# A change to a kernel

A Trainium2 kernel in Tile. Each change is traced through the code before it is run; then its result is given, and at the end why.

## The inputs

From the reference program:

~~~python
D_MODEL = 1024
BATCH = 1
SEQ = 512
DEPTH = 1
GRID_W = 64
CTX_LEN = 256
N_HEADS = 8
N_KV_HEADS = 2
HEAD_DIM = 128
ATTN_DIM = N_HEADS * HEAD_DIM
KV_DIM = N_KV_HEADS * HEAD_DIM
Q_BLOCK = 128
ROPE_THETA = 10000.0
ROPE_AXIS_DIM = HEAD_DIM // 2
SSM_DIM = 512
SSM_GROUP = 16
N_SSM_GROUPS = SSM_DIM // SSM_GROUP
SSM_STATE = 64
N_DIRECTIONS = 2
DT_MIN = 1e-3
DT_MAX = 1e-1
N_BRANCHES = 2
Q_END = ATTN_DIM
K_END = Q_END + KV_DIM
V_END = K_END + KV_DIM
U_END = V_END + SSM_DIM
D_IN = U_END + N_BRANCHES * D_MODEL
D_FF = 2816
CONV_W = 3
N_MOD = 6
EPS = 1e-6
kernel_name = 'hybrid_s5_gqa_convffn_dit_prefix'
~~~

The reference program's inputs, by name, type and shape:

~~~text
x: float32 [1, 512, 1024]
c: float32 [1, 1024]
ctx: float32 [1, 256, 1024]
c_ctx: float32 [1024]
w_mod: float32 [1, 1024, 6144]
b_mod: float32 [1, 6144]
norm1_w: float32 [1, 1024]
norm2_w: float32 [1, 1024]
w_in: float32 [1, 1024, 4096]
q_norm_w: float32 [1, 128]
k_norm_w: float32 [1, 128]
w_attn_br: float32 [1, 1024, 1024]
ssm_lambda_re: float32 [1, 2, 32, 64]
ssm_lambda_im: float32 [1, 2, 32, 64]
ssm_log_dt: float32 [1, 2, 32]
ssm_b_re: float32 [1, 2, 32, 64, 16]
ssm_b_im: float32 [1, 2, 32, 64, 16]
ssm_c_re: float32 [1, 2, 32, 16, 64]
ssm_c_im: float32 [1, 2, 32, 16, 64]
ssm_d: float32 [1, 512]
w_glu: float32 [1, 512, 2048]
w_out: float32 [1, 1024, 1024]
w_up: float32 [1, 1024, 5632]
conv_w: float32 [1, 3, 5632]
conv_b: float32 [1, 5632]
w_down: float32 [1, 2816, 1024]
final_norm_w: float32 [1024]
~~~

## The kernel

This version passes the check below.

~~~python
import math
from contextlib import ExitStack
import concourse.bass as bass
import concourse.tile as tile
from concourse import mybir
from concourse._compat import with_exitstack
from concourse.tile_scheduler import get_on_chip_tiles_written_by_instruction
F32 = mybir.dt.float32
F32R = mybir.dt.float32r
I32 = mybir.dt.int32
AF = mybir.ActivationFunctionType
OP = mybir.AluOpType
AX = mybir.AxisListType
D = 1024
KT = 8
L = 512
LC = 256
HEADS = 8
KVH = 2
HD = 128
REP = HEADS // KVH
NKEY = LC + L
NJ = 22
EPS = 1e-6
WR = 3
LOADS = "xxwcw"
WU_V = ()
DISC_V = 0
CADD = 0
PSA = ()
PSG = ()
GSG = ()
GAG = ()
BLK_IN = 1
BLK_OUT = 2
NGS = 8
MODJ = 3
PO2 = 2
PO3 = 0
PAB2 = 2
CBH = 0
CBV = 0
TA = (8, 8)
XN_V = (8, 8)
WAB_V = ()
WO_V = (1, 3, 5, 7)
MODS_ATT = [[0], [1], [2], [3], [], [], [], []]
MODS_MRG = [[4], [5], [], [], [], [], [], []]
NP = 7
NPT = 2
QN = 1
NGA = 8
FILL = [[("glu", 2 * i), ("glu", 2 * i + 1)] for i in range(4)] + [[]] * 4
K_ORDER = (0, 1, 2, 3, 4, 5, 6, 7)
MAGIC = 12582912.0
TWO_PI = 2.0 * math.pi
TWO_PI_LO = 6.283185005187988
PI_LO = 3.1415925025939941
C1 = 6.28125
C2 = 0.0019350051879882812
C3 = TWO_PI - C1 - C2
PV_BMOD, PV_N1, PV_N2, PV_FN = 0, 48, 56, 64
PV_QK, PV_C, PV_CW, PV_CB = 72, 74, 90, 222
PV_N = 266
CS_ID, CS_KA, CS_KB = 0, 128, 128 + 104
CS_E = 128 + 104 + 128
CS_N = CS_E + 32
SEC = 208
@with_exitstack
def hybrid_layer_kernel(ctx: ExitStack, tc: tile.TileContext, io, out):
    nc = tc.nc
    V, A, G, T, S = nc.vector, nc.scalar, nc.gpsimd, nc.tensor, nc.sync
    sb = ctx.enter_context(tc.tile_pool(name="sb", bufs=1))
    phase = ExitStack()
    scr = phase.enter_context(tc.tile_pool(name="ssm", bufs=1))
    def tz(shape, tag, bufs=1, dt=F32):
        return tl(shape, tag, bufs, dt, scr)
    pp = ctx.enter_context(tc.tile_pool(name="pp", bufs=1, space=bass.MemoryType.PSUM))
    def tl(shape, tag, bufs=1, dt=F32, pool=None):
        return (pool or sb).tile([128] + list(shape), dt, tag=tag, name=tag, bufs=bufs)
    def t2(n=512):
        return tl([n], "tg", 4)
    SLOTS = {"x8": 2, "h8": 4, "c8": 2, "y8": 1, "w8": 2, "g12": 2, "k12": 1}
    def k8(tag, shape, dt=F32):
        return tl(shape, tag, SLOTS[tag], dt)
    def rows(tag, dt=F32R, alloc=k8):
        t = [alloc(tag, [4, 512], dt) for _ in range(2)]
        return [t[i // 4][:, i % 4] for i in range(8)]
    def bank(name="ps", tag="a"):
        return pp.tile([128, 512], F32, tag=tag, name=name, bufs=2)
    acts = {"load": None, "run": []}
    def nosync(ins, prev):
        tc.add_manual_dep(ins, prev.name, mybir.DependencyInfo(mybir.DependencyClass.NoSync, mybir.DependencyReason.DATA),
                          reason="order")
    def table(name):
        i = A.preload_act_table_set(name).ins
        for p in acts["run"]:
            nosync(i, p)
        acts["load"], acts["run"] = i, [i]
    def act(*a, **k):
        i = A.activation(*a, **k).ins
        nosync(i, acts["load"])
        acts["run"].append(i)
    def bank2(name="ps2"):
        return pp.tile([128, 2, 512], F32, tag="s", name=name, bufs=2)
    def f(x):
        return x.bitcast(F32)
    last = [None]
    def mm(ps, l, r, start, stop):
        last[0] = T.matmul(ps, l, r, start=start, stop=stop).ins
    def mm3(ps, l, r, start, stop):
        mm(ps, l[0], r[0], start, False)
        mm(ps, l[1], r[0], False, False)
        mm(ps, l[0], r[1], False, stop)
    def split(src, hi, lo, eng=V):
        A.copy(hi, src)
        eng.tensor_tensor(lo, src, f(hi), op=OP.subtract)
    def weight(src, shape, eng=G, to=None):
        h, l = to or (tl(shape, "wh", 2, F32R), tl(shape, "wl", 2, F32R))
        n, c = (shape[0], shape[1]) if len(shape) > 1 else (1, shape[0])
        step = max(1, 512 // c)
        for i in range(0, n, step):
            m = min(step, n - i)
            pieces = (src, h, l) if len(shape) == 1 else (src[:, i:i + m], h[:, i:i + m], l[:, i:i + m])
            r = tl([m, c] if len(shape) > 1 else [c], "wr", WR)
            S.dma_start(r, pieces[0])
            split(r, pieces[1], pieces[2], eng)
        return h, l
    def ap_of(base, dims, part=None):
        return bass.AP(tensor=base.tensor, offset=base.offset, ap=[base.ap[0]] + dims)
    def in_order():
        seen, last = set(), {}
        for i in list(nc.cur_bb.bb.instructions):
            for t in get_on_chip_tiles_written_by_instruction(i):
                if t.name in seen:
                    continue
                seen.add(t.name)
                p = last.get(t.tag)
                if p is not None and p.name != i.name:
                    nosync(i, p)
                last[t.tag] = i
    pv = tl([PV_N], "pv")
    S.dma_start(pv, io["pv"])
    sp = tz([96], "sp")
    S.dma_start(sp, io["sp"])
    sd = tl([4], "sd")
    cst = tl([CS_N], "cst")
    S.dma_start(cst, io["cst"])
    ident = cst[:, CS_ID:CS_ID + 128]
    ones = tl([128], "ones")
    G.memset(ones, 1.0)
    cc = tl([8], "cc")
    for i, val in enumerate([EPS, 0.5 * math.pi, MAGIC, 1.0, 0.0, 0.0, 1.0]):
        G.memset(cc[:, i:i + 1], val)
    eps, half_pi, magic, pick = cc[:, 0:1], cc[:, 1:2], cc[:, 2:3], cc[:, 3:7]
    wms = {}
    def load_wm():
        k = len(wms)
        if k < KT:
            wms[k] = k8("w8" if k & 2 else "g12", [KT, 256])
            S.dma_start(wms[k], io["wmA"][k])
    x = [None] * 8
    cx = k8("y8", [KT, LC])
    i = 0
    for what in LOADS:
        if what == "x":
            xt = k8("x8", [4, L])
            S.dma_start(xt, io["x"][:, 4 * i:4 * i + 4])
            x[4 * i:4 * i + 4] = [xt[:, j] for j in range(4)]
            i += 1
        elif what == "c":
            S.dma_start(cx, io["ctx"])
            S.dma_start(sd, io["sd"])
        else:
            load_wm()
    table("natural_log_exp_and_others")
    cs = tl([16], "cs")
    cin = pv[:, PV_C:PV_C + 16]
    act(cs, cin, AF.Exp, scale=-1.0)
    V.tensor_scalar(cs, cs, 1.0, None, op0=OP.add)
    V.reciprocal(cs, cs)
    V.tensor_tensor(cs, cs, cin, op=OP.mult)
    def sum_squares(acc, src, i, last, ps):
        if i == 0:
            A.activation(acc, src, AF.Square)
            return
        sq = t2(acc.shape[1])
        A.activation(sq, src, AF.Square)
        if i < last:
            (V if acc.shape[1] == 512 or CADD else G).tensor_tensor(acc, acc, sq, op=OP.add)
        else:
            mm(ps, ones, acc, True, False)
            mm(ps, ones, sq, False, True)
    def rstd_of(ps, n, dst, scale, b):
        act(dst, ps, AF.Ln, scale=scale, bias=b)
        act(dst, dst, AF.Exp, scale=-0.5)
    def rstd_first(src, n):
        ps = bank("n1", "b")[:, :n]
        acc = tz([n], "ts", 2)
        for k in range(KT):
            sum_squares(acc, src(k), k, KT - 1, ps)
        rs = tz([n], "st", 2)
        rstd_of(ps, n, rs, 1.0 / D, eps)
        return rs
    rs_x = rstd_first(lambda k: x[k], L)
    rs_c = rstd_first(lambda k: cx[:, k], LC)
    sc1b = tl([8], "sc1b")
    V.tensor_scalar(sc1b, pv[:, PV_BMOD + 8:PV_BMOD + 16], 1.0, None, op0=OP.add)
    am = tl([KT, 2], "am")
    shm = tl([KT, 2], "shm")
    hh, hl = rows("h8"), rows("h8")
    ch, cl = k8("c8", [KT, LC], F32R), k8("c8", [KT, LC], F32R)
    csp = tz([KT, 32], "tp", 2)
    G.memset(csp, 0.0)
    V.tensor_copy(csp[:, :, 0:2], cs.rearrange("p (j m) -> p j m", m=2))
    turned = []
    def mod1(k):
        ps = bank("mod")
        for j in range(KT):
            c = 32 * (j % 4)
            i = T.matmul(ps[c:c + 32, 0:256], csp[:, j], wms[k][:, j], start=j < 4, stop=j >= 4, tile_position=(0, c)).ins
            if j == (MODJ if k > 1 else 0) and turned:
                nosync(i, turned.pop())
        row = tz([256], "gt", 2)
        V.tensor_copy(row, ps[:, 0:256])
        for v in range(2):
            i = T.matmul(ps[:, 256 + 2 * v:258 + 2 * v], row[:, 128 * v:128 * v + 128], cst[:, CS_E:CS_E + 2],
                         start=True, stop=True).ins
        turned.append(i)
        finish(k, ps[:, 256:258], ps[:, 258:260])
    def finish(k, sh, sc):
        V.scalar_tensor_tensor(am[:, k], sc, sc1b[:, k:k + 1],
                               pv[:, PV_N1 + k:PV_N1 + k + 1].to_broadcast([128, 2]), op0=OP.add, op1=OP.mult)
        V.tensor_scalar(shm[:, k], sh, pv[:, PV_BMOD + k:PV_BMOD + k + 1], None, op0=OP.add)
    ul = [bank2("ul") for _ in range(2)]
    uc = [bank("uc", "b") for _ in range(2)]
    for n, k in enumerate(K_ORDER):
        wh, wl = weight(io["wu"][k], [512], V if n in WU_V else G)
        load_wm()
        load_wm()
        mod1(k)
        for src, rs, size, hi, lo, m in ((x[k], rs_x, L, hh[k], hl[k], 0), (cx[:, k], rs_c, LC, ch[:, k], cl[:, k], 1)):
            (V if n < XN_V[m] else G).tensor_tensor(src, src, rs, op=OP.mult)
            A.activation(hi, src, AF.Identity, scale=am[:, k, m:m + 1], bias=shm[:, k, m:m + 1])
            if n < TA[m]:
                A.activation(src, src, AF.Identity, scale=am[:, k, m:m + 1], bias=shm[:, k, m:m + 1])
            else:
                V.tensor_scalar(src, src, am[:, k, m:m + 1], shm[:, k, m:m + 1], op0=OP.mult, op1=OP.add)
            V.tensor_tensor(lo, src, f(hi), op=OP.subtract)
        for s in range(4):
            sl = slice(128 * s, 128 * s + 128)
            w = (wh[:, sl], wl[:, sl])
            mm3(ul[s // 2][:, s % 2], w, (hh[k], hl[k]), n == 0, n == KT - 1)
            mm3(uc[s // 2][:, 256 * (s % 2):256 * (s % 2) + 256], w, (ch[:, k], cl[:, k]),
                n == 0 and s % 2 == 0, n == KT - 1 and s % 2 == 1)
    u = tl([16, 192], "k12")
    dram = ctx.enter_context(tc.tile_pool(name="dram", bufs=1, space=bass.MemoryType.DRAM))
    for s in range(4):
        us = tz([4, 192], "p", 2)
        A.copy(us[:, :, 0:64], uc[s // 2][:, 256 * (s % 2):256 * (s % 2) + 256].rearrange("p (t c) -> p t c", t=4))
        A.copy(us[:, :, 64:192], ul[s // 2][:, s % 2].rearrange("p (c t) -> p t c", t=4))
        ud = dram.tile([128, 4, 192], F32, tag="ud", name="ud", bufs=4)
        S.dma_start(ud, us)
        for t in range(4):
            S.dma_start(u[32 * t:32 * t + 32, 4 * s:4 * s + 4], ud[:, t].rearrange("(k p) c -> p k c", k=4))
    zt = tz([20, 32], "tab", 2)
    zn = []
    def sm(name):
        zn.append(name)
        return zt[:, len(zn) - 1]
    def tt(o, a, b, op, eng=V):
        eng.tensor_tensor(o, a, b, op=op)
    lr, li, ld = sp[:, 0:32], sp[:, 32:64], sp[:, 64:96]
    dtt, ldt, mag, rho, ang = sm("dt"), sm("ldt"), sm("mag"), ld, sm("ang")
    act(dtt, ld, AF.Exp)
    tt(ldt, lr, dtt, OP.mult)
    act(mag, ldt, AF.Exp)
    act(rho, ldt, AF.Exp, scale=4.0)
    tt(ang, li, dtt, OP.mult)
    def wrap(a, r, n):
        V.tensor_scalar(n, a, 1.0 / TWO_PI, MAGIC, op0=OP.mult, op1=OP.add)
        V.tensor_scalar(n, n, MAGIC, None, op0=OP.subtract)
        V.scalar_tensor_tensor(r, n, -C1, a, op0=OP.mult, op1=OP.add)
        V.scalar_tensor_tensor(r, n, -C2, r, op0=OP.mult, op1=OP.add)
        V.scalar_tensor_tensor(r, n, -C3, r, op0=OP.mult, op1=OP.add)
    z1, z2, ang4 = sm("n"), sm("n2"), sm("a4")
    r1, r4 = sm("r1"), sm("r4")
    wrap(ang, r1, z1)
    V.tensor_scalar(r1, r1, PI_LO, -PI_LO, op0=OP.min, op1=OP.max)
    V.tensor_scalar(ang4, ang, 4.0, None, op0=OP.mult)
    wrap(ang4, r4, z2)
    fr, fhi, flo = sm("fr"), sm("fhi"), sm("flo")
    V.tensor_scalar(fr, r4, 1.0 / TWO_PI, None, op0=OP.mult)
    V.tensor_scalar(fhi, fr, 192.0, None, op0=OP.add)
    V.tensor_scalar(fhi, fhi, 192.0, None, op0=OP.subtract)
    tt(flo, fr, fhi, OP.subtract)
    table("silu_and_others")
    sn, co, ab = sm("sn"), sm("co"), sm("ab")
    act(sn, r1, AF.Sin)
    A.activation(ab, r1, AF.Abs)
    act(co, ab, AF.Sin, scale=-1.0, bias=half_pi)
    hs = tz([5, 2, 32], "hs")
    ws = tz([4, 2, 32], "ws")
    tt(hs[:, 1, 0], mag, co, OP.mult)
    tt(hs[:, 1, 1], mag, sn, OP.mult)
    c1, c2 = sm("c1"), sm("c2")
    DE = V if DISC_V else G
    def cmul(o, a, b):
        tt(c1, a[:, 0], b[:, 0], OP.mult, DE)
        tt(c2, a[:, 1], b[:, 1], OP.mult, DE)
        tt(o[:, 0], c1, c2, OP.subtract, DE)
        tt(c1, a[:, 0], b[:, 1], OP.mult, DE)
        tt(c2, a[:, 1], b[:, 0], OP.mult, DE)
        tt(o[:, 1], c1, c2, OP.add, DE)
    cmul(hs[:, 2], hs[:, 1], hs[:, 1])
    cmul(hs[:, 3], hs[:, 2], hs[:, 1])
    cmul(hs[:, 4], hs[:, 2], hs[:, 2])
    den, nr = sm("den"), sm("nr")
    tt(c1, lr, lr, OP.mult, DE)
    tt(c2, li, li, OP.mult, DE)
    tt(den, c1, c2, OP.add, DE)
    V.reciprocal(den, den)
    V.tensor_scalar(nr, hs[:, 1, 0], 1.0, None, op0=OP.subtract)
    ni = hs[:, 1, 1]
    tt(c1, nr, lr, OP.mult, DE)
    tt(c2, ni, li, OP.mult, DE)
    tt(c1, c1, c2, OP.add, DE)
    tt(ws[:, 0, 0], c1, den, OP.mult, DE)
    tt(c1, ni, lr, OP.mult, DE)
    tt(c2, nr, li, OP.mult, DE)
    tt(c1, c1, c2, OP.subtract, DE)
    tt(ws[:, 0, 1], c1, den, OP.mult, DE)
    for e in range(1, 4):
        cmul(ws[:, e], ws[:, 0], hs[:, e])
    ka = cst[:, CS_KA:CS_KA + 104].rearrange("p (c a) -> p c a", c=8)
    kb = cst[:, CS_KB:CS_KB + 128].rearrange("p (c a) -> p c a", c=8)
    wa, wb = tz([32, 13], "wa"), tz([32, 16], "wb")
    for s in range(4):
        for kk, w, n in ((ka, wa, 13), (kb, wb, 16)):
            fh = fhi[:, 8 * s:8 * s + 8, None].to_broadcast([128, 8, n])
            fl = flo[:, 8 * s:8 * s + 8, None].to_broadcast([128, 8, n])
            o = w[:, 8 * s:8 * s + 8]
            ta, tq = tz([8, n], "pw1"), tz([8, n], "pw2")
            tt(ta, kk, fh, OP.mult, G)
            V.tensor_scalar(tq, ta, MAGIC, None, op0=OP.add)
            V.tensor_scalar(tq, tq, MAGIC, None, op0=OP.subtract)
            tt(ta, ta, tq, OP.subtract, G)
            tt(tq, kk, fl, OP.mult, G)
            tt(o, ta, tq, OP.add, G)
    wpads, hpads = ([k8(t, [2, 2, 4, 128]) for t in ("w8", "x8")] for _ in range(2))
    for t in wpads + hpads:
        G.memset(t, 0.0)
    y = k8("y8", [4, 512])
    blocks, tabs = {}, {}
    def padded(src, scal, cols, pad, slot):
        sre = scal[:, 0, cols]
        sim = scal[:, 1, cols]
        p1, p2 = tz([2, 8, 16], "pw1"), tz([2, 8, 16], "pw2")
        for p, sc_ in ((p1, sre), (p2, sim)):
            tt(p, src, sc_[:, None, :, None].to_broadcast([128, 2, 8, 16]), OP.mult, G)
        s0, s1 = slot
        for g in range(2):
            pa = slice(64 * g, 64 * g + 64)
            for ri in range(2):
                b0 = pad[pa, ri, 0, 0, s0 * 32 + g * 16:]
                o = ap_of(b0, [[512 + (s1 - s0) * 32, 2], [128, 4], [1, 16]])
                a_, b_ = p1[pa, ri], p2[pa, 1 - ri]
                tt(o, a_.rearrange("p (d k) q -> p d k q", d=2), b_.rearrange("p (d k) q -> p d k q", d=2),
                   OP.add if ri else OP.subtract)
    def s5_in(s):
        cols = slice(8 * s, 8 * s + 8)
        bb, cb_, cp = tz([2, 8, 16], "bb"), tz([2, 8, 16], "cb"), tz([2, 8, 32], "cp")
        S.dma_start(bb, io["sb"][s])
        S.dma_start(cb_, io["sc"][s])
        S.dma_start(cp, io["scp"][s])
        for e in range(4):
            padded(bb, ws[:, e], cols, wpads[s % 2], (3 - e, e))
        cn = tz([8, 32], "pw1")
        V.tensor_scalar(cn, cp[:, 1], -1.0, None, op0=OP.mult)
        kps = bank("kps", "b")
        for d in range(2):
            for ri, c in enumerate((cp[:, 0], cn)):
                for k in range(4):
                    T.matmul(kps[32 * k:32 * k + 32, 128 * d:128 * d + 128], c[:, d * 4 + k], wpads[s % 2][:, ri, d, k],
                             start=ri == 0, stop=ri == 1, tile_position=(0, 32 * k))
        lags = tz([8, 32], "pw2")
        for o, i, n in ((0, 0, 3), (3, 4, 4), (7, 3, 1)):
            V.transpose(lags[:, o:o + n].rearrange("p l q -> p (l q)"), kps[:, 32 * i:32 * i + 32 * n])
        V.tensor_tensor(lags[:, 3], lags[:, 3], lags[:, 7], op=OP.add)
        V.scalar_tensor_tensor(lags[:, 3], cst[:, CS_E:CS_E + 32], sd[:, s:s + 1], lags[:, 3], op0=OP.mult, op1=OP.add)
        tp = tz([4, 4, 32], "tp", 2)
        for k in range(4):
            for t in range(4):
                z = lags[32 * k:32 * k + 32, t:t + 4][:, ::-1]
                if (t + k) % 2:
                    A.copy(tp[32 * t:32 * t + 32, k], z)
                else:
                    V.tensor_copy(tp[32 * t:32 * t + 32, k], z)
        blocks[s] = cb_, tp
    def s5_out(s):
        cols = slice(8 * s, 8 * s + 8)
        for e in range(1, 5):
            padded(blocks[s][0], hs[:, e], cols, hpads[s % 2], (e - 1, 4 - e))
    def turn(pair):
        s, k = divmod(pair, 4)
        cp2 = slice(8 * s + k, 8 * s + 8, 4)
        wv, wq = tz([2, 13, 16], "wv"), tz([2, SEC], "wq")
        tt(wv, wa[:, cp2, :, None].to_broadcast([128, 2, 13, 16]),
           wb[:, cp2, None, :].to_broadcast([128, 2, 13, 16]), OP.add, G)
        wv = wv.rearrange("p c a b -> p c (a b)")
        A.activation(wq, wv, AF.Identity, bias=magic)
        V.scalar_tensor_tensor(wv, wq, MAGIC, wv, op0=OP.subtract, op1=OP.subtract)
        A.activation(wq, wv, AF.Abs)
        tab = tz([2, 420], "tab", 2)
        tv = tab[:, :, 0:2 * SEC].rearrange("p c (d n) -> p c d n", d=2)
        act(tv[:, 0], wq, AF.Sin, scale=-TWO_PI_LO, bias=half_pi)
        act(tv[:, 1], wv, AF.Sin, scale=-TWO_PI_LO)
        tabs[pair] = tv, tab.rearrange("p c (d n) -> p c d n", d=2)
    def s5_pair(pair, yps):
        s, k = divmod(pair, 4)
        tv, tout = tabs.pop(pair)
        tp = blocks[s][1]
        gps = bank("gps", "b")
        for d in range(2):
            for ri in range(2):
                i = 2 * d + ri
                T.transpose(gps[:, 128 * i:128 * i + 128], wpads[s % 2][:, ri, d, k], ident)
        gt = tz([4, 128], "gt", 2)
        A.copy(gt, gps.rearrange("p (i n) -> p i n", i=4))
        gp = bank2("gp")
        for d in range(2):
            for ri in range(2):
                i = 2 * d + ri
                mm(gp[:, d, 192 * ri:192 * ri + 192], gt[:, i], u[:, pair], True, True)
        gv = gp[:, :, 0:384].rearrange("p d (r n) -> p d r n", r=2)
        p1, p2 = tz([2, 2, 192], "p", 2), tz([2, 2, 192], "p", 2)
        cosb = tv[:, 0, :, None, 0:192].to_broadcast([128, 2, 2, 192])
        sinb = tv[:, 1, :, None, 0:192].to_broadcast([128, 2, 2, 192])
        tt(p1, gv, cosb, OP.mult)
        tt(p2, gv, sinb, OP.mult)
        tt(p1[:, :, 0], p1[:, :, 0], p2[:, :, 1], OP.add)
        tt(p1[:, :, 1], p2[:, :, 0], p1[:, :, 1], OP.subtract)
        st = tz([768], "st", 2)
        sv = [ap_of(st[:, 322 * d:], [[192, 2], [1, 254]]) for d in range(2)]
        for ri in range(2):
            c0 = 8 * s + k
            V.tensor_tensor_scan(sv[0][:, ri, 0:192], rho[:, c0:c0 + 1].to_broadcast([128, 192]), p1[:, 0, ri], 0.0,
                                 op0=OP.mult, op1=OP.add)
            c0 += 4
            V.tensor_tensor_scan(sv[1][:, ri, 253:189:-1], rho[:, c0:c0 + 1].to_broadcast([128, 64]),
                                 p1[:, 1, ri, 63::-1], 0.0, op0=OP.mult, op1=OP.add)
            V.tensor_tensor_scan(sv[1][:, ri, 189:61:-1], rho[:, c0:c0 + 1].to_broadcast([128, 128]),
                                 p1[:, 1, ri, 191:63:-1], sv[1][:, ri, 190:191], op0=OP.mult, op1=OP.add)
        q1, q2 = (tz([2, 2, 128], "ts", 2) for _ in range(2))
        sv = ap_of(st[:, 63:], [[322, 2], [192, 2], [1, 128]])
        e1, e2 = (V, V) if pair >= 14 else (G, V if pair % 2 else G)
        tt(q1, sv, tout[:, 0, :, None, 63:191].to_broadcast([128, 2, 2, 128]), OP.mult, e1)
        tt(q2, sv, tout[:, 1, :, None, 63:191].to_broadcast([128, 2, 2, 128]), OP.mult, e1)
        tt(q1[:, :, 0], q1[:, :, 0], q2[:, :, 1], OP.add, e2)
        tt(q1[:, :, 1], q1[:, :, 1], q2[:, :, 0], OP.subtract, e2)
        o = yps[:, 128 * k:128 * k + 128]
        mm(o, tp[:, k], u[:, pair, 64:192], True, False)
        for d in range(2):
            for ri in range(2):
                mm(o, hpads[s % 2][:, ri, d, k], q1[:, d, ri], False, d + ri == 2)
    def s5_end(s, yps):
        for t in range(4):
            A.copy(y[32 * s:32 * s + 32, :, t::4], yps[32 * t:32 * t + 32].rearrange("p (k c) -> p k c", k=4))
    s5_in(0)
    turn(0)
    turn(1)
    s5_out(0)
    def proj(src, i, tag="a", eng=G):
        w = weight(src[i], [KT, 128], eng)
        ps = bank("proj", tag)
        for k in range(KT):
            mm3(ps, (w[0][:, k], w[1][:, k]), (hh[k], hl[k]), k == 0, k == KT - 1)
        return ps
    rc, rsn = tl([512], "rc"), tl([512], "rsn")
    S.dma_start(rc, io["rope"][0])
    S.dma_start(rsn, io["rope"][1])
    def rope(ps, qk, o, t1, t2):
        A.mul(t2, ps, pv[:, PV_QK + qk:PV_QK + qk + 1])
        G.tensor_tensor(o, t2, rc, op=OP.mult)
        for a, b in ((slice(0, 64), slice(64, 128)), (slice(64, 128), slice(0, 64))):
            G.tensor_tensor(t1[a], t2[b], rsn[b], op=OP.mult)
        G.tensor_tensor(o, o, t1, op=OP.add)
    kk = k8("g12", [2, KVH, NKEY], F32R)
    table("natural_log_exp_and_others")
    kh, kl = kk[:, 0], kk[:, 1]
    for g in range(KVH):
        w = weight(io["wk"][g], [KT, 128])
        for n, off in ((LC, 0), (L, LC)):
            ps = bank("kp")[:, :n]
            for k in range(KT):
                mm3(ps, (w[0][:, k], w[1][:, k]), (hh[k], hl[k]) if off else (ch[:, k], cl[:, k]), k == 0, k == KT - 1)
            ss = bank("kss")[:, :n]
            sq = t2()
            A.activation(sq[:, :n], ps, AF.Square)
            mm(ss, ones, sq[:, :n], True, True)
            kr = t2(n)
            if off:
                rope(ps, 1, kr, t2(), t2())
            else:
                A.mul(kr, ps, pv[:, PV_QK + 1:PV_QK + 2])
            rs = sq[:, :n]
            rstd_of(ss, n, rs, 1.0 / HD, eps)
            G.tensor_tensor(kr, kr, rs, op=OP.mult)
            split(kr, kh[:, g, off:off + n], kl[:, g, off:off + n])
    table("silu_and_others")
    for s in range(4):
        yps = bank("yps", "b")
        for k in range(4):
            if s < 3 and k == BLK_IN:
                s5_in(s + 1)
            if s < 3 and k == BLK_OUT:
                s5_out(s + 1)
            s5_pair(4 * s + k, yps)
            if 4 * s + k + 2 < 16:
                turn(4 * s + k + 2)
        s5_end(s, yps)
    wv_ = [weight(io["wv"][i], [4, 256]) for i in range(2)]
    vv = k8("g12", [2, 6, 256], F32R)
    vh, vl = vv[:, 0], vv[:, 1]
    for j in range(6):
        ps = bank("vp")[:, :256]
        for k in range(KT):
            if j < 2:
                st_ = (ch[:, k, 128 * j:128 * j + 128], cl[:, k, 128 * j:128 * j + 128])
            else:
                st_ = (hh[k][:, 128 * j - 256:128 * j - 128], hl[k][:, 128 * j - 256:128 * j - 128])
            w = wv_[k // 4]
            mm3(ps, st_, (w[0][:, k % 4], w[1][:, k % 4]), k == 0, k == KT - 1)
        split(ps, vh[:, j], vl[:, j])
    ga, ms = rows("c8", F32), rows("x8", F32)
    def gate(kind, i, eng):
        act((ga if kind == "wga" else ms)[i], proj(io[kind], i, "a", eng), AF.Tanh, scale=0.5)
    for i in range(NGA):
        gate("wga", i, G if i in GAG else V)
    for i in range(NGS):
        gate("wgs", i, G if i in GSG else V)
    phase.close()
    phase = ExitStack()
    scr = phase.enter_context(tc.tile_pool(name="attn", bufs=1))
    mods = tl([2, 4, KT], "mods")
    def more_mods(i, after=None):
        v, half = divmod(i, 2)
        c = slice(4 * half, 4 * half + 4)
        for t in range(4):
            for s in range(2):
                wm = tz([512], "wmb", 2)
                d = S.dma_start(wm, io["wmB"][v, half, t, s]).ins
                if after is not None:
                    nosync(d, after)
                V.scalar_tensor_tensor(wm, wm, 1.0, cbs[s], op0=OP.mult, op1=OP.mult,
                                       accum_out=mods[:, s, v, 4 * half + t:4 * half + t + 1])
        V.tensor_tensor(mods[:, 0, v, c], mods[:, 0, v, c], mods[:, 1, v, c], op=OP.add)
        o = PV_BMOD + 16 + 8 * v + 4 * half
        V.tensor_tensor(mods[:, 0, v, c], mods[:, 0, v, c], pv[:, o:o + 4], op=OP.add)
    yh, yl = k8("w8", [4, 512], F32R), k8("w8", [4, 512], F32R)
    table("gelu_apprx_tanh_and_others")
    act(y, y, AF.Gelu_apprx_tanh)
    split(y, yh, yl)
    def glu(i):
        w = weight(io["wglu"][i], [4, 256])
        pa, pb = bank("ga"), bank("gb", "b")
        for p, o in ((pa, 0), (pb, 128)):
            for k in range(4):
                mm3(p, (w[0][:, k, o:o + 128], w[1][:, k, o:o + 128]), (yh[:, k], yl[:, k]), k == 0, k == 3)
        tb = t2()
        act(tb, pb, AF.Tanh, scale=0.5)
        V.scalar_tensor_tensor(tb, tb, 1.0, pa, op0=OP.add, op1=OP.mult)
        V.scalar_tensor_tensor(ms[i], ms[i], 1.0, tb, op0=OP.add, op1=OP.mult)
    table("exp_and_others")
    def newton_rsqrt(ss, y):
        xv, t = tz([4], "nx", 2), tz([4], "nt", 2)
        V.tensor_scalar(xv, ss, EPS * HD, None, op0=OP.add)
        V.tensor_scalar(y.bitcast(I32), xv.bitcast(I32), -0.5, float(0x5f3759df), op0=OP.mult, op1=OP.add)
        for _ in range(3):
            V.tensor_tensor(t, y, y, op=OP.mult)
            V.scalar_tensor_tensor(t, t, -0.5, xv, op0=OP.mult, op1=OP.mult)
            V.scalar_tensor_tensor(y, t, 1.5, y, op0=OP.add, op1=OP.mult)
    def query(h):
        ps = proj(io["wq"], h, "b")
        sq = t2()
        A.activation(sq, ps, AF.Square)
        qr = t2()
        rope(ps, 0, qr, t2(), t2())
        qh, ql = tz([512], "qh", 2, F32R), tz([512], "ql", 2, F32R)
        split(qr, qh, ql)
        return qh, ql, sq
    def query_norm(qh, ql, sq):
        ssp = bank("qss")
        by = sq.rearrange("p (b c r) -> p c b r", b=4, c=4)
        for c in range(4):
            T.matmul(ssp[32 * c:32 * c + 32, 0:128], ones[:, 0:32], by[:, c], start=True, stop=True,
                     tile_position=(0, 32 * c))
        st = tz([128], "nst")
        V.transpose(st, ssp[:, 0:128])
        rq = tz([4], "rq", 2)
        newton_rsqrt(st[:, 0:128:32], rq)
        return qh, ql, rq
    ah, al = [], []
    nxt = [query_norm(*query(0)), query_norm(*query(1))]
    for h in range(HEADS):
        g = h // REP
        if h % 4 == 0:
            for o, t in zip((ah, al), ("k12", "y8") if h < 4 else ("w8", "w8")):
                t = k8(t, [4, 512], F32R)
                o += [t[:, i] for i in range(4)]
        qh, ql, rq = nxt[h]
        P = [tz([NKEY], "P", NP) for _ in range(4)]
        sm_, nb = tz([4], "sum", 2), tz([4], "nb", 2)
        for b in range(4):
            sc_ = bank2("sc")
            qs = (qh[:, 128 * b:128 * b + 128], ql[:, 128 * b:128 * b + 128])
            mm3(sc_[:, 0], qs, (kh[:, g, 0:512], kl[:, g, 0:512]), True, True)
            mm3(sc_[:, 1, 0:256], qs, (kh[:, g, 512:768], kl[:, g, 512:768]), True, True)
            sv = sc_.rearrange("p a b -> p (a b)")[:, 0:NKEY]
            V.tensor_reduce(nb[:, b:b + 1], sv, axis=AX.X, op=OP.max)
            V.scalar_tensor_tensor(nb[:, b:b + 1], nb[:, b:b + 1], -1.0, rq[:, b:b + 1], op0=OP.mult, op1=OP.mult)
            act(P[b], sv, AF.Exp, scale=rq[:, b:b + 1], bias=nb[:, b:b + 1], accum_out=sm_[:, b:b + 1])
            V.reciprocal(sm_[:, b:b + 1], sm_[:, b:b + 1])
            if b in PSA:
                A.mul(P[b], P[b], sm_[:, b:b + 1])
            elif b in PSG:
                G.tensor_tensor(P[b], P[b], sm_[:, b:b + 1].to_broadcast([128, NKEY]), op=OP.mult)
            else:
                V.tensor_scalar(P[b], P[b], sm_[:, b:b + 1], None, op0=OP.mult)
        for kind, i in FILL[h]:
            glu(i) if kind == "glu" else gate(kind, i, G)
        if h + 2 < HEADS:
            nxt.append(query(h + 2))
        po = bank("po", "b")
        for j in range(6):
            tps = bank("tps")
            for b in range(4):
                T.transpose(tps[:, 128 * b:128 * b + 128], P[b][:, 128 * j:128 * j + 128], ident)
            pth, ptl = tz([512], "pth", NPT, F32R), tz([512], "ptl", NPT, F32R)
            split(tps, pth, ptl)
            vs = slice(128 * g, 128 * g + 128)
            mm3(po, (vh[:, j, vs], vl[:, j, vs]), (pth, ptl), j == 0, j == 5)
            if j == QN and h + 2 < HEADS:
                nxt[h + 2] = query_norm(*nxt[h + 2])
        split(po, ah[h], al[h])
        if h == CBH:
            cb = tz([2, 512], "cb")
            (V if CBV else G).tensor_tensor(cb.rearrange("p h (k c) -> p (h k) c", k=4), ident[:, None, :].to_broadcast([128, KT, 128]),
                            cs[:, 0:16:2, None].to_broadcast([128, KT, 128]), op=OP.mult)
            ps = bank2("cb")
            for s in range(2):
                mm(ps[:, s], ones, cb[:, s], True, True)
            A.copy(cb, ps)
            cbs = [cb[:, 0], cb[:, 1]]
        for i in MODS_ATT[h]:
            more_mods(i, last[0])
    g1, sh2, sc2, g2 = (mods[:, 0, v] for v in range(4))
    mh, ml = rows("h8"), rows("h8")
    for i in range(8):
        tg = t2()
        w = weight(io["wab"][i], [KT, 128], V if i in WAB_V else G)
        if i < PAB2:
            if i % 2 == 0:
                pab2 = bank2("pab2")
            ps = pab2[:, i % 2]
        else:
            ps = bank("pab")
        for k in range(KT):
            mm3(ps, (w[0][:, k], w[1][:, k]), (ah[k], al[k]), k == 0, k == KT - 1)
        V.scalar_tensor_tensor(tg, ga[i], 1.0, ps, op0=OP.add, op1=OP.mult)
        V.scalar_tensor_tensor(tg, tg, 2.0, ms[i], op0=OP.mult, op1=OP.add)
        split(tg, mh[i], ml[i])
        for j in MODS_MRG[i]:
            more_mods(j, last[0])
    g1q, a2 = tl([KT], "g1q"), tl([KT], "a2")
    V.tensor_scalar(g1q, g1, 0.25, None, op0=OP.mult)
    V.scalar_tensor_tensor(a2, sc2, 1.0, pv[:, PV_N2:PV_N2 + 8], op0=OP.add, op1=OP.mult)
    cbs = [tl([512], t) for t in ("rc", "rsn")]
    for s in range(2):
        A.copy(cbs[s], cb[:, s])
    phase.close()
    scr = ctx.enter_context(tc.tile_pool(name="tail", bufs=1))
    x1, xts = [], []
    for i in range(2):
        xt = k8("x8", [4, L])
        xts.append(xt)
        S.dma_start(xt, io["x"][:, 4 * i:4 * i + 4])
        x1 += [xt[:, j] for j in range(4)]
    room = []
    for tag, n in (("g12", 3), ("g12", 3), ("w8", 2), ("w8", 2), ("k12", 3), ("y8", 2), ("c8", 2)):
        t = k8(tag, [n, KT, 128], F32R)
        room += [t[:, i] for i in range(n)]
    wos = []
    for i in range(8):
        wos.append(weight(io["wo"][i], [KT, 128], V if i in WO_V else G, (room[2 * i], room[2 * i + 1])))
    halves = [slice(0, 256), slice(256, 512)]
    sps = bank("n2", "b")
    accs = tz([512], "accs")
    rs2 = t2()
    t8 = lambda tag, shape, dt: tz(shape, tag, 4, dt)
    fh, fl = rows("t8", alloc=t8), rows("t8", alloc=t8)
    table("natural_log_exp_and_others")
    po2 = [None]
    def out_proj(i, c):
        if (c.start == 0 and i < PO2) or (c.start > 0 and i < PO3):
            if i % 2 == 0:
                po2[0] = bank2("po2")
            ps = po2[0][:, i % 2, :256]
        else:
            ps = bank("po2")[:, :256]
        for k in range(KT):
            mm3(ps, (wos[i][0][:, k], wos[i][1][:, k]), (mh[k][:, c], ml[k][:, c]), k == 0, k == KT - 1)
        V.scalar_tensor_tensor(x1[i][:, c], ps, g1q[:, i:i + 1], x1[i][:, c], op0=OP.mult, op1=OP.add)
        sum_squares(accs[:, c], x1[i][:, c], i, 7, sps[:, c])
    def norm2(c):
        rstd_of(sps[:, c], 256, rs2[:, c], 1.0 / D, eps)
        for k in range(KT):
            t = t2(256)
            V.scalar_tensor_tensor(t, x1[k][:, c], a2[:, k:k + 1], rs2[:, c], op0=OP.mult, op1=OP.mult)
            acts["run"].append(A.activation(fh[k][:, c], t, AF.Identity, bias=sh2[:, k:k + 1]).ins)
            V.scalar_tensor_tensor(fl[k][:, c], t, sh2[:, k:k + 1], f(fh[k][:, c]), op0=OP.add, op1=OP.subtract)
    for c in halves:
        for i in range(8):
            out_proj(i, c)
        norm2(c)
    table("silu_and_others")
    acth, actl = [], []
    for tag, n in (("w8", 4), ("c8", 4), ("h8", 4), ("h8", 4), ("g12", 6)):
        for o in (acth, actl):
            t = k8(tag, [n, 512], F32R)
            o += [t[:, i] for i in range(n)]
    for j in range(NJ):
        zs = []
        ws2 = [weight(io["wup"][j, half], [KT, 128]) for half in range(2)]
        if j < 2:
            both = bank2("up2")
            for c in halves:
                for half, w in enumerate(ws2):
                    for k in range(KT):
                        mm3(both[:, half, c], (w[0][:, k], w[1][:, k]), (fh[k][:, c], fl[k][:, c]), k == 0, k == KT - 1)
        for half, w in enumerate(ws2):
            if j < 2:
                ps = both[:, half]
            else:
                ps = bank("up")
                for k in range(KT):
                    mm3(ps, (w[0][:, k], w[1][:, k]), (fh[k], fl[k]), k == 0, k == KT - 1)
            i = half * NJ + j
            cw = [pv[:, PV_CW + 44 * t + i:PV_CW + 44 * t + i + 1] for t in range(3)]
            z = tz([512], "zc", 4)
            A.activation(z, ps, AF.Identity, scale=cw[1], bias=pv[:, PV_CB + i:PV_CB + i + 1])
            V.scalar_tensor_tensor(z[:, 1:512], ps[:, 0:511], cw[0], z[:, 1:512], op0=OP.mult, op1=OP.add)
            V.scalar_tensor_tensor(z[:, 0:511], ps[:, 1:512], cw[2], z[:, 0:511], op0=OP.mult, op1=OP.add)
            zs.append(z)
        sg = t2()
        act(sg, zs[1], AF.Silu)
        G.tensor_tensor(sg, sg, zs[0], op=OP.mult)
        split(sg, acth[j], actl[j])
        if j in (4, 10):
            more_mods(6 if j == 4 else 7)
    fps = bank("fn", "b")
    accs = tz([512], "accs")
    table("natural_log_exp_and_others")
    rsf = t2()
    for i in range(8):
        ws2 = []
        for q in range(3):
            n = (8, 8, 6)[q]
            if i == 7 and q != 1:
                both = [t8("t8", [16, 128], F32R) for _ in range(2)]
            to = None if i < 7 else [b[:, 8 * (q % 2):8 * (q % 2) + n] for b in both]
            w = weight(io["wdn"][i][:, 8 * q:8 * q + n], [n, 128], G, to)
            ws2 += [(w[0][:, k], w[1][:, k]) for k in range(n)]
            if i < 7:
                if q == 0:
                    ps = bank("down")
                for j in range(8 * q, 8 * q + n):
                    mm3(ps, ws2[j], (acth[j], actl[j]), j == 0, j == NJ - 1)
        for c in [slice(0, 512)] if i < 7 else halves:
            if i == 7:
                ps = bank("down")
                for j in range(NJ):
                    mm3(ps[:, c], ws2[j], (acth[j][:, c], actl[j][:, c]), j == 0, j == NJ - 1)
            V.scalar_tensor_tensor(x1[i][:, c], ps[:, c], g2[:, i:i + 1], x1[i][:, c], op0=OP.mult, op1=OP.add)
            sum_squares(accs[:, c], x1[i][:, c], i, 7, fps[:, c])
            A.mul(x1[i][:, c], x1[i][:, c], pv[:, PV_FN + i:PV_FN + i + 1])
            if i == 7:
                rstd_of(fps[:, c], 256, rsf[:, c], 1.0 / D, eps)
                for q in range(8):
                    (G if q % 3 == 1 else V).tensor_tensor(x1[q][:, c], x1[q][:, c], rsf[:, c], op=OP.mult)
                    if q % 2:
                        S.dma_start(out[:, q - 1:q + 1, c], xts[q // 4][:, q % 4 - 1:q % 4 + 1, c])
    in_order()
def _layout(i):
    import numpy as np
    def cols(a):
        return a.reshape(-1, 128).T
    a = {k: np.asarray(v) for k, v in i.items()}
    dt = a["x"].dtype
    io = {}
    io["x"] = a["x"][0].T.reshape(8, 128, L).transpose(1, 0, 2)
    io["ctx"] = a["ctx"][0].reshape(64, 4, D).transpose(2, 1, 0).reshape(8, 128, LC).transpose(1, 0, 2)
    perm = np.concatenate([np.arange(0, HD, 2), np.arange(1, HD, 2)])
    qn, kn = a["q_norm_w"][0], a["k_norm_w"][0]
    cond = np.stack([cols(a["c"][0]), cols(a["c_ctx"])], 2).reshape(128, 16)
    io["pv"] = np.concatenate([
        cols(a["b_mod"][0]), cols(a["norm1_w"][0]), cols(a["norm2_w"][0]), cols(a["final_norm_w"]),
        np.stack([qn[perm], kn[perm]], 1), cond,
        np.concatenate([cols(a["conv_w"][0, t]) for t in range(3)], 1), cols(a["conv_b"][0])], 1)
    def pairs(v):
        v = v.reshape(2, 4, 4, 2, 64, *v.shape[3:])
        r = tuple(range(5, v.ndim))
        return v.transpose(3, 4, 1, 0, 2, *r).reshape(128, 32, *v.shape[5:])
    full = lambda v: np.broadcast_to(v[:, :, None], (2, 32, 64))
    io["sp"] = np.concatenate([pairs(a["ssm_lambda_re"][0]), pairs(a["ssm_lambda_im"][0]),
                               pairs(full(a["ssm_log_dt"][0]))], 1)
    bl = lambda re, im: np.stack([re, im], 1).reshape(128, 2, 4, 8, -1).transpose(2, 0, 1, 3, 4)
    io["sb"] = bl(pairs(a["ssm_b_re"][0]), pairs(a["ssm_b_im"][0]))
    cre, cim = (pairs(a[n][0].transpose(0, 1, 3, 2)) for n in ("ssm_c_re", "ssm_c_im"))
    io["sc"] = bl(cre, cim)
    def pad(v):
        o = np.zeros((128, 32, 2, 16), dt)
        o[:64, :, 0], o[64:, :, 1] = v[:64], v[64:]
        return o.reshape(128, 32, 32)
    io["scp"] = bl(pad(cre), pad(cim))
    io["sd"] = a["ssm_d"][0].reshape(4, 4, 32).transpose(1, 2, 0).reshape(128, 4)
    fwd_a, bwd_a = list(range(13)), [3, 2, 1, 0, 11, 10, 9, 8, 7, 6, 5, 4, 3]
    ka = np.array([fwd_a] * 4 + [bwd_a] * 4, dt) * 16
    kb = np.array([list(range(16))] * 4 + [list(range(15, -1, -1))] * 4, dt)
    io["cst"] = np.concatenate([np.eye(128, dtype=dt), np.broadcast_to(ka.reshape(1, -1), (128, 104)),
                                np.broadcast_to(kb.reshape(1, -1), (128, 128)),
                                np.tile(np.eye(32, dtype=dt), (4, 1))], 1)
    rows, colp = np.divmod(np.arange(L), 64)
    inv = (np.float32(10000.0) ** (-np.arange(0, 64, 2, dtype=np.float32) / np.float32(64))).astype(np.float32)
    an = np.concatenate([rows.astype(np.float32)[None] * inv[:, None], colp.astype(np.float32)[None] * inv[:, None]], 0)
    c_, s_ = np.cos(an), np.sin(an)
    io["rope"] = np.stack([np.concatenate([c_, c_], 0), np.concatenate([s_, -s_], 0)]).astype(dt)
    wm = a["w_mod"][0].reshape(8, 128, 6, 8, 128)
    io["wmA"] = wm[:, :, 0:2].transpose(3, 1, 0, 2, 4).reshape(8, 128, 8, 256)
    io["wmB"] = wm[:, :, 2:].reshape(2, 512, 4, 2, 4, 128).transpose(2, 3, 4, 0, 5, 1)
    w = a["w_in"][0]
    q, k, v, u, gs = w[:, :1024], w[:, 1024:1280], w[:, 1280:1536], w[:, 1536:2048], w[:, 2048:]
    def tiles(m, n=128):
        return m.reshape(m.shape[0] // 128, 128, m.shape[1] // n, n).transpose(2, 1, 0, 3)
    io["wq"] = tiles(q.reshape(D, HEADS, HD)[:, :, perm].reshape(D, -1))
    io["wk"] = tiles(k.reshape(D, KVH, HD)[:, :, perm].reshape(D, -1))
    io["wv"] = v.reshape(2, 4, 128, 256).transpose(0, 2, 1, 3)
    io["wu"] = u.reshape(8, 128, 512)
    io["wga"], io["wgs"] = tiles(gs[:, :D]), tiles(gs[:, D:])
    io["wab"], io["wo"] = tiles(a["w_attn_br"][0]), tiles(a["w_out"][0])
    wg = a["w_glu"][0].reshape(4, 4, 32, 2, 8, 128)
    io["wglu"] = wg.transpose(4, 0, 2, 1, 3, 5).reshape(8, 128, 4, 256)
    io["wup"] = tiles(a["w_up"][0]).reshape(2, NJ, 128, 8, 128).transpose(1, 0, 2, 3, 4)
    io["wdn"] = tiles(a["w_down"][0])
    return {k: np.ascontiguousarray(v) for k, v in io.items()}
def kernel(**inputs):
    import numpy as np
    import concourse.bacc as _bacc
    from concourse.bass_utils import run_bass_kernel_spmd as _run
    arrays = _layout(inputs)
    nc = _bacc.Bacc("TRN2", target_bir_lowering=False, num_devices=1)
    io = {n: nc.dram_tensor(n, v.shape, mybir.dt.from_np(v.dtype), kind="ExternalInput").ap() for n, v in arrays.items()}
    out = nc.dram_tensor("out", (128, KT, L), F32, kind="ExternalOutput").ap()
    with tile.TileContext(nc, schedule_with_timeline_sim=True) as tc:
        hybrid_layer_kernel(tc, io, out)
    r = _run(nc, [arrays], core_ids=[0])
    got = np.asarray(r.results[0]["out"])
    return np.ascontiguousarray(got.transpose(1, 0, 2).reshape(D, L).T)[None]
~~~

## The check

Each version is built for the chip and then run in the instruction-level simulator with its race detector on. The run must end, and the outputs must be finite and agree with the reference within bounds. A version can fail by a data race, a semaphore race, a deadlock, NaN or inf, wrong values, a read of memory that it has not written, or a refusal by the build. The simulator fills memory that was never written with NaN and refuses most reads of bytes that still belong to an earlier tile. Tile gives a tile its slot at its first write; tiles of one tag take their slots in the order in which the code first writes them, while other ready work may be reordered; a deadlock over slots is found when the kernel is built.

## Change 1, to the kernel above

~~~diff
--- before.py
+++ after.py
@@ -31,9 +31,11 @@
 PSG = ()
 GSG = ()
 GAG = ()
-BLK_IN = 1
-BLK_OUT = 2
+BLK_IN = 0
+BLK_OUT = 3
 NGS = 8
+BLK_NEAR = 3
+YT = "a"
 MODJ = 3
 PO2 = 2
 PO3 = 0
@@ -51,6 +53,12 @@
 QN = 1
 NGA = 8
 FILL = [[("glu", 2 * i), ("glu", 2 * i + 1)] for i in range(4)] + [[]] * 4
+V_ = [("v", i) for i in range(6)]
+GA_ = [("wga", i) for i in range(8)]
+GS_ = [("wgs", i) for i in range(8)]
+SEQ = V_ + GA_
+S5F = [SEQ[i:i + 1] for i in range(16)]
+AFT = [t for t in V_ + GA_ + GS_ if t not in sum(S5F, [])]
 K_ORDER = (0, 1, 2, 3, 4, 5, 6, 7)
 MAGIC = 12582912.0
 TWO_PI = 2.0 * math.pi
@@ -375,7 +383,10 @@
         S.dma_start(cp, io["scp"][s])
         for e in range(4):
             padded(bb, ws[:, e], cols, wpads[s % 2], (3 - e, e))
-        cn = tz([8, 32], "pw1")
+        blocks[s] = cb_, cp
+    def s5_near(s):
+        cb_, cp = blocks[s]
+        cn = tz([8, 32], "bb")
         V.tensor_scalar(cn, cp[:, 1], -1.0, None, op0=OP.mult)
         kps = bank("kps", "b")
         for d in range(2):
@@ -383,7 +394,7 @@
                 for k in range(4):
                     T.matmul(kps[32 * k:32 * k + 32, 128 * d:128 * d + 128], c[:, d * 4 + k], wpads[s % 2][:, ri, d, k],
                              start=ri == 0, stop=ri == 1, tile_position=(0, 32 * k))
-        lags = tz([8, 32], "pw2")
+        lags = tz([8, 32], "bb")
         for o, i, n in ((0, 0, 3), (3, 4, 4), (7, 3, 1)):
             V.transpose(lags[:, o:o + n].rearrange("p l q -> p (l q)"), kps[:, 32 * i:32 * i + 32 * n])
         V.tensor_tensor(lags[:, 3], lags[:, 3], lags[:, 7], op=OP.add)
@@ -467,6 +478,7 @@
         for t in range(4):
             A.copy(y[32 * s:32 * s + 32, :, t::4], yps[32 * t:32 * t + 32].rearrange("p (k c) -> p k c", k=4))
     s5_in(0)
+    s5_near(0)
     turn(0)
     turn(1)
     s5_out(0)
@@ -508,21 +520,12 @@
             G.tensor_tensor(kr, kr, rs, op=OP.mult)
             split(kr, kh[:, g, off:off + n], kl[:, g, off:off + n])
     table("silu_and_others")
-    for s in range(4):
-        yps = bank("yps", "b")
-        for k in range(4):
-            if s < 3 and k == BLK_IN:
-                s5_in(s + 1)
-            if s < 3 and k == BLK_OUT:
-                s5_out(s + 1)
-            s5_pair(4 * s + k, yps)
-            if 4 * s + k + 2 < 16:
-                turn(4 * s + k + 2)
-        s5_end(s, yps)
-    wv_ = [weight(io["wv"][i], [4, 256]) for i in range(2)]
+    wv_ = []
     vv = k8("g12", [2, 6, 256], F32R)
     vh, vl = vv[:, 0], vv[:, 1]
-    for j in range(6):
+    def value(j):
+        if not wv_:
+            wv_.extend(weight(io["wv"][i], [4, 256]) for i in range(2))
         ps = bank("vp")[:, :256]
         for k in range(KT):
             if j < 2:
@@ -532,13 +535,35 @@
             w = wv_[k // 4]
             mm3(ps, st_, (w[0][:, k % 4], w[1][:, k % 4]), k == 0, k == KT - 1)
         split(ps, vh[:, j], vl[:, j])
-    ga, ms = rows("c8", F32), rows("x8", F32)
+    gates = {}
     def gate(kind, i, eng):
-        act((ga if kind == "wga" else ms)[i], proj(io[kind], i, "a", eng), AF.Tanh, scale=0.5)
-    for i in range(NGA):
-        gate("wga", i, G if i in GAG else V)
-    for i in range(NGS):
-        gate("wgs", i, G if i in GSG else V)
+        if kind not in gates:
+            gates[kind] = rows("c8" if kind == "wga" else "x8", F32)
+        act(gates[kind][i], proj(io[kind], i, "a", eng), AF.Tanh, scale=0.5)
+    def fill(kind, i):
+        if kind == "v":
+            value(i)
+        elif kind == "glu":
+            glu(i)
+        else:
+            gate(kind, i, G if i in (GAG if kind == "wga" else GSG) else V)
+    for s in range(4):
+        yps = bank("yps", YT)
+        for k in range(4):
+            if s < 3 and k == BLK_IN:
+                s5_in(s + 1)
+            if s < 3 and k == BLK_NEAR:
+                s5_near(s + 1)
+            if s < 3 and k == BLK_OUT:
+                s5_out(s + 1)
+            s5_pair(4 * s + k, yps)
+            if 4 * s + k + 2 < 16:
+                turn(4 * s + k + 2)
+            for a_ in S5F[4 * s + k]:
+                fill(*a_)
+        s5_end(s, yps)
+    for a_ in AFT:
+        fill(*a_)
     phase.close()
     phase = ExitStack()
     scr = phase.enter_context(tc.tile_pool(name="attn", bufs=1))
@@ -570,7 +595,7 @@
         tb = t2()
         act(tb, pb, AF.Tanh, scale=0.5)
         V.scalar_tensor_tensor(tb, tb, 1.0, pa, op0=OP.add, op1=OP.mult)
-        V.scalar_tensor_tensor(ms[i], ms[i], 1.0, tb, op0=OP.add, op1=OP.mult)
+        V.scalar_tensor_tensor(gates["wgs"][i], gates["wgs"][i], 1.0, tb, op0=OP.add, op1=OP.mult)
     table("exp_and_others")
     def newton_rsqrt(ss, y):
         xv, t = tz([4], "nx", 2), tz([4], "nt", 2)
@@ -627,8 +652,8 @@
                 G.tensor_tensor(P[b], P[b], sm_[:, b:b + 1].to_broadcast([128, NKEY]), op=OP.mult)
             else:
                 V.tensor_scalar(P[b], P[b], sm_[:, b:b + 1], None, op0=OP.mult)
-        for kind, i in FILL[h]:
-            glu(i) if kind == "glu" else gate(kind, i, G)
+        for a_ in FILL[h]:
+            fill(*a_)
         if h + 2 < HEADS:
             nxt.append(query(h + 2))
         po = bank("po", "b")
@@ -667,8 +692,8 @@
             ps = bank("pab")
         for k in range(KT):
             mm3(ps, (w[0][:, k], w[1][:, k]), (ah[k], al[k]), k == 0, k == KT - 1)
-        V.scalar_tensor_tensor(tg, ga[i], 1.0, ps, op0=OP.add, op1=OP.mult)
-        V.scalar_tensor_tensor(tg, tg, 2.0, ms[i], op0=OP.mult, op1=OP.add)
+        V.scalar_tensor_tensor(tg, gates["wga"][i], 1.0, ps, op0=OP.add, op1=OP.mult)
+        V.scalar_tensor_tensor(tg, tg, 2.0, gates["wgs"][i], op0=OP.mult, op1=OP.add)
         split(tg, mh[i], ml[i])
         for j in MODS_MRG[i]:
             more_mods(j, last[0])
~~~

### Trace

1. The diff, hunk by hunk.
 - Constants: `BLK_IN` goes 1→0, `BLK_OUT` 2→3, with new `BLK_NEAR = 3` and `YT = "a"`.
 - New lists `V_`, `GA_`, `GS_`, `SEQ`, `S5F`, `AFT`.
 - `s5_in` ends after its `padded` calls with `blocks[s] = cb_, cp`. The new `s5_near` does the lag work, with `cn` moved from tag `pw1` to `bb` and `lags` from `pw2` to `bb`.
 - `s5_near(0)` is called after `s5_in(0)`.
 - The value projection becomes `value(j)` with a lazily filled `wv_`; `vv` (tag `g12`) is named before the S5 loop.
 - `ga, ms` become `gates`, allocated on first use in `c8` and `x8`.
 - The S5 loop moves below and runs `fill` after each pair; `yps` moves from PSUM tag `b` to `a`; `AFT` follows.
 - `glu`, the attention fill and the merge use `gates` and `fill`.

2. The lists. `SEQ` has 6 + 8 = 14 entries. `S5F[0..5]` is v0..v5, `S5F[6..13]` is wga0..7, and `S5F[14]`, `S5F[15]` are empty slices. `AFT` keeps what is not in `sum(S5F, [])`, which is exactly wgs0..7. So all 22 tasks run once each, and no gate or value block is dropped or doubled.

3. Does `blocks[s]` hold the right pair at each read? Before the loop: `s5_in(0)` stores (cb, cp), `s5_near(0)` unpacks them and stores (cb, tp), `s5_out(0)` reads index 0. At s=0, k=0 `s5_in(1)` stores (cb, cp) under key 1; pairs 0 to 3 read only `blocks[0][1]`, a tp. At k=3 the near test stands before the out test, so `blocks[1]` is (cb, tp) when `s5_out(1)` and pair 4 read it. At s=2 the same holds for key 3, and s=3 skips all three calls by `s < 3`.

4. Tags `cb` and `cp`, one slot each. cb(s+1) is loaded at k=0 of block s. The last reader of cb(s) is `s5_out(s)`, traced at k=3 of block s-1, or ahead of the loop for s=0. cp(s+1) is held from k=0 to k=3 and read by `s5_near(s+1)`; cp(s)'s readers are in `s5_near(s)`, already traced. No slot waits for a later instruction.

5. Tag `bb`, one slot, now three tiles per block. First writes run bb(s) DMA, cn(s) by `V.tensor_scalar`, lags(s) by `V.transpose`, bb(s+1). bb's last readers are the `padded` multiplies, all in `s5_in`. cn is last read by the ri=1 matmuls into `kps`. Does lags need cn alive? The transposes read only `kps`, so cn can be released first. lags is read by the copies into `tp`, all inside `s5_near`. The chain has no cycle. Sizes: bb is 2·8·16 = 256 elements and cn and lags 8·32 = 256, so the slot does not grow.

6. Are lags and wpads complete when read? Transposes cover lags 0..2, 3..6 and 7: all eight. `wpads[(s+1)%2]` is filled by four `padded` calls (e=0..3) in `s5_in(s+1)`, on tiles memset earlier. The rewriting at k=0 of block s overwrites what block s-1 read in its transposes; these are tracked tile accesses earlier in the trace, so the write waits for them. `hpads[(s+1)%2]` at k=3 has the same distance: its last readers were pairs of block s-1.

7. Tag `tp`, two slots: tp(s+1) at k=3 of block s needs tp(s-1) released. Its last reader is pair 4(s-1)+3. For s=0 the earlier tiles are csp and tp(0); csp died with `mod1`. That leaves two live tiles at most.

8. PSUM `a`, two slots, one bank each. yps(s) is first written in pair 4s and held until `s5_end(s)`. Each fill takes one more `a` bank (`vp` or `proj`) and frees it after `split` or the Tanh. Can the third tile be stuck behind yps? Slots come from a free pool, so vp1 takes vp0's bank while yps stays. By hand: yps(0), v0, v1, v2, v3 in the second bank, then yps(1). If v3 frees before yps(0) does, yps(1) takes its bank and v4 waits for `s5_end(0)`. That needs only pair 3's `gps` (`b`), `gp` (`s`) and vector work, none of which waits on an `a` tile. The wait ends. In `b`, `kps` and `gps` are left, with more room than before.

9. Accumulation bits. The PSUM rule in the Trainium skill is that a `first_mm` clears the bits of the whole bank over the quadrants written, so a foreign start in yps's bank would spoil an open group. The vp and proj groups lie in other tiles, hence other banks. Within yps, pair k's five matmuls precede pair k+1's start in the trace and target the same tile; that sequence is untouched by the diff.

10. Tags `wh`/`wl`, two slots. `value(0)` loads both halves of wv and they stay live until v5 (pair 5). Does any other `weight` fall between? Pairs 0..5 fill only v; `s5_in`, `s5_near`, `turn` and `s5_pair` call no `weight`. wga0's weight at pair 6 comes after v5's last matmul. [4,256] and [8,128] are both 1024 elements.

11. `c8` holds ch and cl; v0 and v1 read them. `gates["wga"]` first writes there at pair 6, and wga4 opens the second tile at pair 10. All ch/cl readers (wk, v0, v1) are earlier, and ch, cl are 2048 elements as `[4,512]` is.

12. `x8` holds `wpads[1]` and `hpads[1]`, read up to pair 15. `gates["wgs"]` is first written in `AFT`, after the loop. This is the place where putting wgs in `S5F` would have closed a cycle; it is not there. `g12` holds kk and vv only, since the wms tiles on it died with `mod1`.

13. Names and tables. `ms` and `ga` have no remaining reader: `glu` and the merge use `gates`, all eight entries of each written before. `fill` refers to `glu`, defined later but called only from `FILL`. Tanh now mixes with Sin under `silu_and_others`; both were already issued under that one load, and `act` ties each to `acts["load"]`. Value's `A.copy` and its split on V are legal for their memories, as vector and scalar engines read PSUM.

14. Weighing. No fault was followed to a failure. The riskiest new access is yps sharing the two `a` banks with the fill projections; slot allocation from the free pool and yps's independence of any `a` tile close it. Next is `c8` reuse inside the loop, closed by `SEQ = V_ + GA_` placing every ch/cl reader first. The arithmetic is the same work in another order. The forecast is a pass, with residual risk in scheduling over slots.

Verdict before the run: it passes the check (chance of passing: 88 in 100).

### Result

The version passed the check.

## Why change 1 passed

A near version read memory that it had not written, or went out of bounds:

~~~text
RuntimeError: Attempt to read data for sbuf tensor x8_2357 (id: 382) accessed memory that's potentially conflicting with
  - x8_794 (line 80, id: 113)
~~~

From that version to this one (the hunks that bear on the fault; 5 others are left out):

~~~diff
--- before.py
+++ after.py
@@ -32,7 +32,9 @@
 GSG = ()
 GAG = ()
-BLK_IN = 1
-BLK_OUT = 2
-NGS = 4
+BLK_IN = 0
+BLK_OUT = 3
+NGS = 8
+BLK_NEAR = 3
+YT = "a"
 MODJ = 3
 PO2 = 2
@@ -51,5 +53,11 @@
 QN = 1
 NGA = 8
-FILL = [[("glu",2*i),("glu",2*i+1)] for i in range(4)]+[[("wgs",4+i)] for i in range(4)]
+FILL = [[("glu", 2 * i), ("glu", 2 * i + 1)] for i in range(4)] + [[]] * 4
+V_ = [("v", i) for i in range(6)]
+GA_ = [("wga", i) for i in range(8)]
+GS_ = [("wgs", i) for i in range(8)]
+SEQ = V_ + GA_
+S5F = [SEQ[i:i + 1] for i in range(16)]
+AFT = [t for t in V_ + GA_ + GS_ if t not in sum(S5F, [])]
 K_ORDER = (0, 1, 2, 3, 4, 5, 6, 7)
 MAGIC = 12582912.0
@@ -533,11 +536,33 @@
             mm3(ps, st_, (w[0][:, k % 4], w[1][:, k % 4]), k == 0, k == KT - 1)
         split(ps, vh[:, j], vl[:, j])
-    ga, ms = rows("c8", F32), rows("x8", F32)
+    gates = {}
     def gate(kind, i, eng):
-        act((ga if kind == "wga" else ms)[i], proj(io[kind], i, "a", eng), AF.Tanh, scale=0.5)
-    for i in range(NGA):
-        gate("wga", i, G if i in GAG else V)
-    for i in range(NGS):
-        gate("wgs", i, G if i in GSG else V)
+        if kind not in gates:
+            gates[kind] = rows("c8" if kind == "wga" else "x8", F32)
+        act(gates[kind][i], proj(io[kind], i, "a", eng), AF.Tanh, scale=0.5)
+    def fill(kind, i):
+        if kind == "v":
+            value(i)
+        elif kind == "glu":
+            glu(i)
+        else:
+            gate(kind, i, G if i in (GAG if kind == "wga" else GSG) else V)
+    for s in range(4):
+        yps = bank("yps", YT)
+        for k in range(4):
+            if s < 3 and k == BLK_IN:
+                s5_in(s + 1)
+            if s < 3 and k == BLK_NEAR:
+                s5_near(s + 1)
+            if s < 3 and k == BLK_OUT:
+                s5_out(s + 1)
+            s5_pair(4 * s + k, yps)
+            if 4 * s + k + 2 < 16:
+                turn(4 * s + k + 2)
+            for a_ in S5F[4 * s + k]:
+                fill(*a_)
+        s5_end(s, yps)
+    for a_ in AFT:
+        fill(*a_)
     phase.close()
     phase = ExitStack()
@@ -571,5 +596,5 @@
         act(tb, pb, AF.Tanh, scale=0.5)
         V.scalar_tensor_tensor(tb, tb, 1.0, pa, op0=OP.add, op1=OP.mult)
-        V.scalar_tensor_tensor(ms[i], ms[i], 1.0, tb, op0=OP.add, op1=OP.mult)
+        V.scalar_tensor_tensor(gates["wgs"][i], gates["wgs"][i], 1.0, tb, op0=OP.add, op1=OP.mult)
     table("exp_and_others")
     def newton_rsqrt(ss, y):
@@ -628,6 +653,6 @@
             else:
                 V.tensor_scalar(P[b], P[b], sm_[:, b:b + 1], None, op0=OP.mult)
-        for kind, i in FILL[h]:
-            glu(i) if kind == "glu" else gate(kind, i, G)
+        for a_ in FILL[h]:
+            fill(*a_)
         if h + 2 < HEADS:
             nxt.append(query(h + 2))
~~~

The easiest place to break is the in-place update in `glu`: `gates["wgs"][i]` is read before it is rewritten, so each gate must be written first. `AFT` keeps every task not in `sum(S5F, [])`. `SEQ` has 14 entries, all from `V_` and `GA_`, so `AFT` is wgs0 to wgs7. They run before `phase.close()`, and `FILL` calls `glu` only in heads 0 to 3, after that.

The near version shows what this prevents. With `NGS = 4` only wgs0 to wgs3 were written ahead of attention. Its `FILL` put `("glu",2*i)` and `("glu",2*i+1)` in heads 0 to 3 but `("wgs",4+i)` in heads 4 to 7. So glu4, in head 2, read `ms[4]`, the start of the second `x8` tile, which wgs4 would fill only in head 4. The message says a read of `x8_2357` meets bytes of `x8_794`; likely that second tile and an earlier `x8` tile such as `wpads[1]` or `hpads[1]`. The rule, from the check, is that most reads of bytes still belonging to an earlier tile are refused.

The passing kernel before the change was protected by `NGS = 8` and the same `FILL`; after the change `NGS` no longer drives any loop, and `AFT` does its work.

On a chip. No chip run of this version is shown, and a pass in the simulator leaves that open.

The trace in hindsight. The forecast was right. Step 2 (AFT is "exactly wgs0..7") with step 13 ("all eight entries of each written before") decided it, though step 13 did not walk `FILL` against `AFT`.

Step 6, "at k=3 has the same distance", is false: no pair stands between the last `wpads` reader and the k=0 rewrite, while pairs 4s, 4s+1 and 4s+2 stand before the `hpads` rewrite.

Step 11, "All ch/cl readers (wk, v0, v1)", is incomplete: the `mm3(uc[...` products read them too, earlier still, so the order holds.

Step 12's "would have closed a cycle" is not run and depends on where wgs would be placed. The pass settles the doubt of step 8: the build found no deadlock with `yps` in tag `a`.

To carry over. When fill tasks are moved between phases, list for every in-place update, here `glu` on `gates["wgs"][i]`, the task that first writes that entry and check that it is traced earlier for every index, the second tile's included.
